# A change to a kernel

A Trainium2 kernel in raw Bass. Each change is traced through the code before it is run; then its result is given, and at the end why.

## The inputs

From the reference program:

~~~python
D_MODEL = 1024
BATCH = 1
SEQ = 256
DEPTH = 2
CTX_LEN = 256
GRID_W = 64
MLA_HEADS = 8
QK_NOPE_DIM = 64
QK_ROPE_DIM = 32
QK_HEAD_DIM = QK_NOPE_DIM + QK_ROPE_DIM
V_HEAD_DIM = 64
Q_LORA_RANK = 256
KV_LORA_RANK = 128
MLA_OUT = MLA_HEADS * V_HEAD_DIM
CONV_DIM = 512
CONV_K = 3
IN_SPLITS = [Q_LORA_RANK,
             Q_LORA_RANK + KV_LORA_RANK,
             Q_LORA_RANK + KV_LORA_RANK + QK_ROPE_DIM,
             Q_LORA_RANK + KV_LORA_RANK + QK_ROPE_DIM + CONV_DIM,
             Q_LORA_RANK + KV_LORA_RANK + QK_ROPE_DIM + 2 * CONV_DIM]
D_IN = Q_LORA_RANK + KV_LORA_RANK + QK_ROPE_DIM + 3 * CONV_DIM
KV_COL_START = Q_LORA_RANK
KV_COL_END = Q_LORA_RANK + KV_LORA_RANK + QK_ROPE_DIM
MIX_WIDTH = MLA_OUT + CONV_DIM
D_FF = 2816
N_MOD = 9
ROPE_BASE = 10000.0
EPS = 1e-6
Q_BLOCK = 128
ATTN_SCALE = 1.0 / math.sqrt(QK_HEAD_DIM)
DEPTH_2 = 1
D_MIX = D_MODEL
ML_HEADS = 4
ML_HEAD_DIM = 128
ML_WIDTH = ML_HEADS * ML_HEAD_DIM
HG_HEADS = 4
CONV_W = 3
def setup_inputs(seed=0):
    out = dict(first_inputs(seed))
    for name, value in second_inputs(seed + 1).items():
        if name != "x":
            out[name + "_2"] = value
    return out
def setup_inputs(seed=0):
    import zlib
    import numpy as np
    out = dict(_drawn_inputs(seed))
    spreads = {}
    factors = {'ctx': 3.245,
     'b_ada': 3.037,
     'q_norm_w': 8.0,
     'kv_norm_w': 8.0,
     'norm1_w_2': 2.976,
     'mlstm_norm_w_2': 14.704,
     'hgrn_lb_logits_2': 8.0,
     'hgrn_norm_w_2': 3.113,
     'norm2_w_2': 6.541}
    for name, (base, spread) in spreads.items():
        noise = np.random.default_rng([zlib.crc32(name.encode()), seed]).standard_normal(out[name].shape)
        drawn = base * np.exp(spread * noise) if base else spread * noise
        out[name] = __import__('jax').numpy.asarray(drawn.astype(out[name].dtype))
    for name, factor in factors.items():
        out[name] = (out[name] * factor).astype(out[name].dtype)
    return out
~~~

## The kernel

This version passes the check below. Parts that the changes do not touch are left out, as marked.

~~~python
from contextlib import ExitStack
import numpy as np
import concourse.bass as bass
from concourse import mybir
F32 = mybir.dt.float32
F32R = mybir.dt.float32r
U32 = mybir.dt.uint32
ACT = mybir.ActivationFunctionType
ALU = mybir.AluOpType
AX_X = mybir.AxisListType.X
P = 128
D = 1024
KC = D // P
CTX, LAT = 256, 256
T = CTX + LAT
FF = 2816
FC = FF // P
DEPTH = 2
N_MOD, N_MOD_2 = 9, 6
HEADS, NOPE, ROPE, VD = 8, 64, 32, 64
# ... lines 21 to 23 left out
GRID = 64
# ... lines 25 to 31 left out
N_SCALED = 3
MH = 4
MSCALE = P ** -0.5
# ... lines 35 to 53 left out
UP = FC
GROUPS = (KC, KC, FC - 2 * KC)
# ... lines 56 to 120 left out
def build_program(nc, stream, sides_in, columns_in, cond_in, x_in, ctx2_in, params_in, consts_in, out, until=None):
    with ExitStack() as stack:
        def sb(name, shape):
            return stack.enter_context(nc.sbuf_tensor(name, shape, F32))
        raw = [sb(f"raw{s}", [P, KC, UNIT]) for s in range(RING)]
        x = sb("x", [P, KC, T])
        squares = sb("squares", [P, 4, T])
# ... lines 128 to 137 left out
        gates = sb("gates", [P, KC, 2])
# ... lines 139 to 141 left out
        scaled, rms = scratch[:, 0:N_SCALED, :], scratch[:, N_SCALED, :]
        column_products = [scratch[:, 2 * c:2 * c + 2, :].rearrange("p a t -> p (a t)") for c in range(2)]
        shift_strip = sb("shift_strip", [P, KC, 36])
        w_hi = stack.enter_context(nc.sbuf_tensor("w_hi", [P, 2, KC, P], F32R))
        w_lo = stack.enter_context(nc.sbuf_tensor("w_lo", [P, 2, KC, P], F32R))
        with ExitStack() as shared:
            h_hi = shared.enter_context(nc.sbuf_tensor("h_hi", [P, KC, T], F32R))
            h_lo = shared.enter_context(nc.sbuf_tensor("h_lo", [P, KC, T], F32R))
            hidden_hi = shared.enter_context(nc.sbuf_tensor("hidden_hi", [P, FC, T], F32R))
            hidden_lo = shared.enter_context(nc.sbuf_tensor("hidden_lo", [P, FC, T], F32R))
        h = sb("h", [P, 2 * KC, T])
        arena = sb("arena", [P, 2 * FC, T])
        bank = [stack.enter_context(nc.psum_tensor(f"bank{b}", [P, 512], F32)) for b in range(8)]
        sems = {}
        def sem(name):
            if name not in sems:
                sems[name] = stack.enter_context(nc.semaphore(name))
            return sems[name]
# ... lines 160 to 176 left out
        unit_begun = sem("unit_begun")
        half_begun = sem("half_begun")
        half_high = sem("half_high")
        half_ready = sem("half_ready")
        loaded = sem("inputs_loaded")
        x_updated = sem("x_updated")
# ... lines 183 to 188 left out
        NORM_AT = {name: n for n, (name, _, _) in enumerate(NORMS)}
        UPDATED = {name: updates for name, updates, _ in NORMS}
        START = {name: t0 for name, _, t0 in NORMS}
        OUT_BANK = (2, 3, 6, 7, 0, 1, 2, 3)
        PAIR_BANKS = ((0, 1), (2, 3), (6, 7))
        ROW_BANK, TURN_BANK = 4, 5
        TURNED_BANK = (6, 7, 0, 1)
# ... lines 196 to 212 left out
        def raw_parts(name, kc=KC):
# ... lines 214 to 216 left out
        THEN = {"norm20": ("in0", 0), "norm30": ("up20", 0), "norm11": ("up11", 0), "norm21": ("in1", 0), "norm31": ("up21", 0)}
        TAIL = FC - KC
        areas = [((lambda kc: h_hi[:, kc, :]), (lambda kc: h_lo[:, kc, :])),
# ... lines 220 to 231 stand in the diff
        def raw_units(name):
            return 0 if name not in DELAYED else FIRST_RAW if name == "norm10" else RAW_UNITS
        BIAS_BANK = 5
# ... lines 235 to 248 left out
        IN_BANK = (0, 1, 2, 3) + (6, 7, 2, 3) * 3
# ... lines 250 to 253 left out
        class Chain:
# ... lines 255 to 262 left out
            def link(self, instruction):
                self.wait(self.mark(instruction))
# ... lines 265 to 324 left out
        HALVES_BEFORE_UP = DEPTH * (2 * (2 * UP + 8 * len(GROUPS)) + 16 + 8) + 1 + len(HALVES_B) + 8
        gate_h = column_slots.rearrange("p s (k t) -> p (s k) t", t=LAT)
        DECAY_STEPS = (16, 17, 18, 19)
        V_HALVES = [n for n, (name, _) in enumerate(HALVES_B) if name.endswith("_v")]
        WIDE = ("ml_k", "hg_zf", "hg_zb", "ml_v", "hg_v")
        HG_STAGES = ["diagonal"] + list(range(LEVELS + 1))
        N_TAPS = 2 * 8
        acc_b = [[arena[:, 6 + 2 * e + part, 0:LAT] for part in range(2)] for e in range(3)]
        product_b = [arena[:, 12 + e, 0:LAT] for e in range(3)]
        gate_bank = [bank[4 + e][:, 0:LAT] for e in range(2)]
        border_squares = [arena[:, kc, 0:CTX] for kc in range(KC)]
        ctx_h = [arena[:, KC + kc, 0:CTX] for kc in range(KC)]
        ctx_rms, ctx_rinv, rms_row = arena[:, 2 * KC, 0:CTX], arena[:, 2 * KC + 1, 0:CTX], arena[0:1, 2 * KC + 2, 0:CTX]
        CTX_SQUARES, CTX_RMS, CTX_RINV, CTX_SCALED, CTX_HIGH, CTX_LOW = 1, 11, 12, 13, 15, 16
        CTX_SUM = 5
        def later(n):
            return not (isinstance(n, int) and n == 0)
        def spread(j, rows):
            return const("ident", j, 1, rows=rows).broadcast_to([rows, P])
        def lat_valid(direction, c):
# ... lines 345 to 364 left out
        def _(sp):
# ... lines 366 to 369 left out
            for n in range(n_units):
                if n >= RING:
                    sp.wait_ge(unit_begun, n + 2 - RING)
# ... lines 373 to 405 left out
        def _(pe):
            class At:
                half, turned, norms, delayed, biased = 0, 0, 0, 0, 0
            def side_sum(j):
# ... lines 410 to 419 left out
                for kc in range(KC):
                    g = 32 * (kc % 4)
                    last = nc.tensor.matmul(bank[ROW_BANK][g:g + 32, 0:UNIT], cond[:, kc, strip], side_raw[j][:, kc, :],
                                            start=pos == 0 and kc < 4, stop=pos == len(BATCHES[b]) - 1 and kc >= 4,
                                            skip_group_check=True)
# ... lines 425 to 437 left out
            def split_product(acc, half, operand, chunks, first_chunk=0, begins_unit=False, start=True, stop=True):
                pe.wait_ge(half_high, half + 1)
                buffer = At.half % 2
                hi, lo = operand
                for kc in range(chunks):
                    for n, v in enumerate((hi, lo)):
                        last = nc.tensor.matmul(acc, w_hi[:, buffer, kc, :], v(first_chunk + kc), start=start and kc == n == 0,
                                                stop=False)
                        if kc == 0 and n == 0:
                            last.then_inc(half_begun, 1)
                        if kc == 0 and n == 1 and begins_unit:
                            last.then_inc(unit_begun, 1)
                pe.wait_ge(half_ready, half + 1)
                for kc in range(chunks):
                    last = nc.tensor.matmul(acc, w_lo[:, buffer, kc, :], hi(first_chunk + kc), start=False,
# ... lines 453 to 458 stand in the diff
                    for sub, kc in ((0, step), (1, step - 2)):
                        if not 0 <= kc < KC:
                            continue
                        if kc == 0:
                            pe.wait_ge(half_ready, At.half + sub + 1)
                        if sub == 0:
                            await_chunk("h_high", kc)
                        hi, lo = operands[sub]
                        for n, (w, v) in enumerate(((w_hi, hi), (w_lo, hi), (w_hi, lo))):
                            if sub == 0 and n == 2:
                                await_chunk("h_ready", kc)
                            last[sub] = nc.tensor.matmul(accs[sub], w[:, (At.half + sub) % 2, kc, :], v(kc), start=kc == n == 0,
                                                         stop=kc == KC - 1 and n == 2)
                            if kc == n == 0 and sub < units:
                                last[sub].then_inc(unit_begun, 1)
                            if sub == 1 and step == KC - 1 and n == 0:
                                last[sub].then_inc(half_begun, 1)
                At.half += 2
                return last
            def normed(t0, area=0):
                hi, lo = areas[area]
                return (lambda kc: hi(kc)[:, t0:]), (lambda kc: lo(kc)[:, t0:])
# ... lines 481 to 496 left out
            def first_unit(unit, accs, at):
                hi, lo = normed(0, RAW_AREA["norm10"])
                if unit == FIRST_RAW - 1:
                    pe.wait_ge(sem("scale_moved"), 1)
                for sub in range(2):
                    pe.wait_ge(half_high, At.half + 1)
                    buffer = At.half % 2
# ... lines 504 to 529 left out
            def raw_unit(name, unit, accs, start, marks, at):
                n, t0, k = NORM_AT[name], START[name], DELAYED.index(name)
                hi, lo = normed(start, RAW_AREA[name])
                for sub in range(2):
                    pe.wait_ge(half_high, At.half + 1)
                    buffer = At.half % 2
# ... lines 536 to 580 left out
            def joined_sums(kc):
# ... lines 582 to 585 left out
                for tc in range((T - first) // P):
                    last = nc.tensor.matmul(bank[JOINED_BANK][:, 2 * tc:2 * tc + 2], squares[:, kc % 4, first + tc * P:first + (tc + 1) * P],
                                            sum_weights[:, kc, :], start=kc == tc == 0, stop=kc == KC - 1, skip_group_check=True)
                    if kc == KC - 1 and tc == 0:
                        last.then_inc(half_begun, 1)
                last.then_inc(sem("square_added"), 1)
            def joined_spread(name, to):
                chunks = (T - START[name]) // P
                first = chunks if name == "final1" else 0
                pe.wait_ge(sem("diag_ready"), diags_before("final1") + chunks * (2 if name == "final1" else 1))
# ... lines 596 to 599 left out
            def norm_sum(name):
                n, t0 = NORM_AT[name], START[name]
                pe.wait_ge(sem("side_done"), At.turned)
                for k, part in enumerate((square_sum, squares[:, 2, :], squares[:, 3, :])):
# ... lines 604 to 607 left out
                    for tc in range((T - t0) // P):
                        last = nc.tensor.matmul(bank[SUM_BANK][:, tc:tc + 1], part[:, t0 + tc * P:t0 + (tc + 1) * P], ones[:, 0:1],
                                                start=k == tc == 0, stop=k == 2, skip_group_check=True)
                        if k == tc == 0 and joint(name):
                            last.then_inc(half_begun, 1)
# ... lines 613 to 617 left out
            def swiglu(name, norm, norm_after):
                f, t0 = FFNS.index(name), START[norm]
                operand = normed(t0, OPERAND_AREA[norm])
                def pair(p):
                    j, at = p % PAIRS, AT[f"up{name}", p]
                    pe.wait_ge(sem("pair_moved"), p + (UP * f + 1))
                    full_wait(pe, at)
                    accs = [bank[PAIR_BANKS[j][gv]][:, 0:T - t0] for gv in range(2)]
                    if p < raw_units(norm) and norm == "norm10":
                        first_unit(p, accs, at)
                        return
                    if p < raw_units(norm):
                        raw_unit(norm, p, accs, t0, (None, sem("pair_ready")), at)
                        return
                    if p == raw_units(norm) and norm in DELAYED:
                        await_chunk("h_ready", KC - 1)
                    if p == 0:
# ... lines 635 to 641 stand in the diff
                for p in range(UP):
                    pair(p)
                pe.wait_ge(sem("pair_moved"), UP * f + UP + 1)
                down(name, f"ffn{name}", UP * f, t0, norm_after)
            def down(name, update, hidden_before, t0, norm_after):
                before = KC * BANKED.index(update)
                operand = (lambda kc: hidden_parts(name, kc)[0][:, t0:]), (lambda kc: hidden_parts(name, kc)[1][:, t0:])
                for j in range(4 * len(GROUPS)):
                    at = AT[f"down{name}", j]
                    g, pair_of_chunks = j % len(GROUPS), j // len(GROUPS)
                    full_wait(pe, at)
                    if name == "21" and j == CTX_SUM:
                        pe.wait_ge(sem("ctx_added"), KC - 1)
                        nc.tensor.matmul(bank[SUM_BANK][:, 0:CTX], ones, border_squares[0], start=True, stop=True)\
                            .then_inc(sem("ctx_summed"), 1)
                    pe.wait_ge(sem("hidden_ready"), hidden_before + min(KC * (g + 1), FC) if j < len(GROUPS) else hidden_before + FC)
                    if j == 3 * len(GROUPS):
                        pe.wait_ge(x_updated, before_updates(update) + 2)
                    if norm_after == "final1" and g == 2 and j > len(GROUPS):
                        for kc in (2 * pair_of_chunks - 2, 2 * pair_of_chunks - 1):
# ... lines 662 to 669 stand in the diff
                    joined_sums(KC - 2)
                    joined_sums(KC - 1)
                    At.norms = NORM_AT["norm_a"] + 1
                    joined_spread("norm_a", FACTOR_BANK)
                elif norm_after not in DELAYED:
                    norm_sum(norm_after)
            def out_product(name, update, t0, norm_after, await_chunk=None):
# ... lines 677 to 690 stand in the diff
                tag, t0 = f"mix{i}", CTX if i == DEPTH - 1 else 0
                def await_chunk(part, kc):
                    pe.wait_ge(sem(part), h_before(f"norm2{i}") + kc + 1)
# ... lines 694 to 702 left out
                for n in range(16):
# ... lines 704 to 715 left out
                    if n == 4:
                        await_chunk("h_ready", KC - 1)
# ... lines 718 to 734 left out
                for n, (what, j) in enumerate(HEAD_STEPS):
                    acc = bank[IN_BANK[8 + n % 4]]
# ... lines 737 to 744 left out
                    if what == "value":
                        parts = 2 if j == 0 else 1
                        for q in range(parts):
                            some = slice(q * (T // parts), (q + 1) * (T // parts))
                            last = nc.tensor.matmul(acc[:, some], latent[:, 2, j * P:(j + 1) * P], w_v[:, some], start=True, stop=True,
                                                    skip_group_check=True)
# ... lines 751 to 791 left out
                            pe.wait_ge(sem("attended"), seen(i) // 2 + r - 1)
# ... lines 793 to 804 left out
                pe.wait_ge(sem("attended"), seen(i) // 2 + len(units) // 2)
                pe.wait_ge(sem("conv_out"), 4 * i + 4)
                out_product(f"out{i}", tag, t0, f"norm3{i}")
            def projections():
                def await_chunk(part, kc):
# ... lines 810 to 978 left out
            pe.sem_inc(sem("pair_moved"), 3)
# ... lines 980 to 993 left out
                            lambda part, kc: pe.wait_ge(sem("mixed_b" if part == "h_ready" else "out_high"), kc + 1))
                conv_ffn()
        @block.scalar
        def _(act):
# ... lines 998 to 1028 left out
                        nc.scalar.activation(border_squares[kc], x[:, kc, 0:CTX], ACT.Square).then_inc(sem("ctx_squared"), 1)
# ... lines 1030 to 1032 left out
                        .then_inc(sem("ctx_rms"), 1)
# ... lines 1034 to 1100 left out
            def modulate(name, kc):
                hi = areas[OPERAND_AREA[name]][0]
# ... lines 1103 to 1107 left out
                if kc > 0:
                    act.wait_ge(sem("h_lat_ready"), h_before(name) + kc)
                    own.wait(own.n - (1 if kc < KC and t0 == 0 else 0))
                    nc.scalar.activation(hi(kc - 1)[:, t0:], scaled[:, (kc - 1) % N_SCALED, t0:], ACT.Copy).then_inc(sem("h_high"), 1)
# ... lines 1112 to 1133 left out
            def joined_norm():
                chunks = (T - START["final1"]) // P
# ... lines 1136 to 1140 left out
                nc.scalar.activation(norm_rms[:, 0:chunks], sums[:, 1, :], ACT.Sqrt, bias=eps_squared, scale=1.0 / D).then_inc(sem("rms_ready"), 1)
                act.sem_inc(sem("square_ready"), KC)
                nc.scalar.activation(norm_rms[:, chunks:2 * chunks], sums[:, 0, :], ACT.Sqrt, bias=const("eps"), scale=1.0 / D)\
                    .then_inc(sem("rms_ready"), 1)
                convert(AT["gate", 0], 0)
# ... lines 1146 to 1148 left out
                for kc in range(KC):
                    act.wait_ge(sem("h_lat_ready"), h_before("norm_a") + kc + 1)
                    nc.scalar.activation(h_hi[:, kc, CTX:], gate_h[:, kc, :], ACT.Copy).then_inc(sem("h_high"), 1)
            def swiglu(name, norm_name, norm_after):
# ... lines 1153 to 1158 stand in the diff
                    act.wait_ge(sem("bias_moved"), DELAYED.index(norm_name) + 1)
                    for which, a, b in halves(norm_name):
                        last = nc.scalar.activation(squares[:, p, a:b], squares[:, p, a:b], ACT.Silu, bias=delayed_bias[p][0][which])
                        own.mark(last) if which else None
                    own.wait(own.n)
                    last.then_inc(sem("silu_ready"), 1)
                def high(p, j):
                    act.wait_ge(sem("pair_moved"), p + (UP * f + 4))
                    nc.scalar.activation(hidden_parts(name, p)[0][:, t0:], squares[:, j, t0:], ACT.Copy).then_inc(sem("hidden_high"), 1)
# ... lines 1168 to 1220 left out
            def mla_and_conv(i):
# ... lines 1222 to 1242 left out
                for n, (what, j) in enumerate(HEAD_STEPS):
# ... lines 1244 to 1246 left out
                    acc = bank[IN_BANK[8 + n % 4]]
# ... lines 1248 to 1442 left out
                        act.wait_ge(sem("product_b"), p + 1)
# ... lines 1444 to 1451 left out
                        act.wait_ge(sem("product_b"), p + 2)
                    nc.scalar.activation(gate_bank[p % 2], acc_b[j][0], ACT.Silu).then_inc(sem("gate_b"), 1)
                def high(p, j):
                    act.wait_ge(sem("product_b"), p + 4)
# ... lines 1456 to 1488 left out
        def _(dve):
# ... lines 1490 to 1492 left out
            def convert(at, sub, chunks=KC):
                buffer = At.half % 2
# ... lines 1495 to 1546 left out
            def raw_low(name, kc):
                for k, (which, a, b) in enumerate(halves(name)):
                    hi, lo = (part(kc)[:, a:b] for part in areas[RAW_AREA[name]])
# ... lines 1550 to 1552 left out
            def add_square(name, kc):
# ... lines 1554 to 1556 left out
                nc.vector.tensor_tensor(square_sum[:, t0:], square_sum[:, t0:], squares[:, kc % 4, t0:], ALU.add).then_inc(sem("square_added"), 1)
# ... lines 1558 to 1561 left out
            def operand_step(name, kc):
                t0, before = START[name], h_before(name)
                hi, lo = areas[OPERAND_AREA[name]]
                if kc < KC:
                    if kc >= N_SCALED:
                        dve.wait_ge(sem("h_ready"), before + kc - N_SCALED + 1)
                    nc.vector.tensor_tensor(scaled[:, kc % N_SCALED, t0:], x[:, kc, t0:], norm_scale[:, t0:], ALU.mult)\
                        .then_inc(sem("h_scaled"), 1)
                if 1 <= kc <= KC:
                    dve.wait_ge(sem("h_scaled"), before + kc)
                    s, b = modulation(name, kc - 1, 0)
                    target = scaled[:, (kc - 1) % N_SCALED, CTX:]
                    nc.vector.tensor_scalar(target, target, s, b, ALU.mult, ALU.add).then_inc(sem("h_lat_ready"), 1)
# ... lines 1575 to 1581 stand in the diff
                convert(first, 0)
                for kc in range(KC):
                    raw_low(name, kc)
                convert(first, 1)
# ... lines 1586 to 1622 left out
            def norm(name, then=None):
                n, t0 = NORM_AT[name], START[name]
                chunks = (T - t0) // P
# ... lines 1626 to 1634 left out
                if name.startswith("final"):
                    for kc in range(KC):
                        nc.vector.scalar_tensor_tensor(x[:, kc, t0:], x[:, kc, t0:], param(name, kc, 1), factor,
                                                       ALU.mult, ALU.mult).then_inc(x_updated, 1)
# ... lines 1639 to 1641 left out
                for kc in range(KC + 2):
                    if kc < KC:
                        target = gate_h[:, kc, :]
                        nc.vector.tensor_tensor(target, x[:, kc, t0:], factor, ALU.mult).then_inc(sem("h_scaled"), 1)
                    if 1 <= kc <= KC:
                        dve.wait_ge(sem("h_scaled"), before + kc)
                        s, b = modulation(name, kc - 1, 0)
                        target = gate_h[:, kc - 1, :]
                        nc.vector.tensor_scalar(target, target, s, b, ALU.mult, ALU.add)\
                            .then_inc(sem("h_lat_ready"), 1)
                    if kc >= 2:
# ... lines 1653 to 1655 left out
                        hi, lo = areas[OPERAND_AREA[name]]
                        nc.vector.tensor_tensor(lo(c)[:, t0:], gate_h[:, c, :], hi(c)[:, t0:].bitcast(F32), ALU.subtract)\
                            .then_inc(sem("h_ready"), 1)
            def joined_norm():
                n, chunks = NORM_AT["final1"], (T - START["final1"]) // P
                for part in range(2):
                    some = slice(part * chunks, (part + 1) * chunks)
                    dve.wait_ge(sem("rms_ready"), n + part + 1)
                    nc.vector.reciprocal(norm_rinv[:, some], norm_rms[:, some]).then_inc(sem("diag_ready"), chunks)
# ... lines 1665 to 1667 left out
                before, hi, lo = h_before("norm_a"), *areas[OPERAND_AREA["norm_a"]]
                for kc in range(KC + 2):
                    if kc < KC:
                        nc.vector.tensor_tensor(gate_h[:, kc, :], x[:, kc, CTX:], bank[FACTOR_BANK][:, 0:LAT], ALU.mult).then_inc(sem("h_scaled"), 1)
                    if 1 <= kc <= KC:
                        dve.wait_ge(sem("h_scaled"), before + kc)
                        s, b = modulation("norm_a", kc - 1, 0)
                        nc.vector.tensor_scalar(gate_h[:, kc - 1, :], gate_h[:, kc - 1, :], s, b, ALU.mult, ALU.add).then_inc(sem("h_lat_ready"), 1)
                    if kc >= 2:
                        c = kc - 2
                        dve.wait_ge(sem("h_high"), before + c + 1)
                        nc.vector.tensor_tensor(lo(c)[:, CTX:], gate_h[:, c, :], hi(c)[:, CTX:].bitcast(F32), ALU.subtract).then_inc(sem("h_ready"), 1)
            def final_update(kc):
                dve.wait_ge(sem("rinv_spread"), NORM_AT["norm_a"] + 1)
                nc.vector.scalar_tensor_tensor(x[:, kc, CTX:], x[:, kc, CTX:], param("final1", kc, 1), bank[FINAL_BANK][:, 0:LAT],
                                               ALU.mult, ALU.mult).then_inc(x_updated, 1)
# ... lines 1684 to 1689 stand in the diff
                def delayed_products(p=0):
                    dve.wait_ge(sem("pair_ready"), UP * f + p + 1)
                    nc.vector.tensor_tensor(squares[:, p, t0:], bank[PAIR_BANKS[p][0]][:, 0:T - t0], norm_scale[:, t0:], ALU.mult)\
                        .then_inc(sem("gate_scaled"), 1)
                    own.link(nc.vector.tensor_tensor(squares[:, 3, t0:], bank[PAIR_BANKS[p][1]][:, 0:T - t0], norm_scale[:, t0:], ALU.mult))
                def delayed_product(p=0):
                    dve.wait_ge(sem("bias_moved"), DELAYED.index(norm_name) + 1)
                    dve.wait_ge(sem("silu_ready"), UP * f + p + 1)
                    for which, a, b in halves(norm_name):
                        last = nc.vector.scalar_tensor_tensor(squares[:, p, a:b], squares[:, 3, a:b], delayed_bias[p][1][which],
                                                              squares[:, p, a:b], ALU.add, ALU.mult)
                        own.mark(last) if which else None
                    own.wait(own.n)
# ... lines 1703 to 1710 stand in the diff
                elif norm_name in DELAYED:
                    delayed_norm(norm_name, *(AT[f"up{name}", p] for p in range(3)))
                else:
                    convert(AT[f"up{name}", 1], 0)
                for p in range(1, UP):
# ... lines 1716 to 1729 left out
                    if p + 1 < UP:
                        convert(AT[f"up{name}", p + 1], 0)
                    else:
                        convert(AT[f"down{name}", 0], 0, GROUPS[0])
                    rest(p - 1, (p - 1) % PAIRS)
                    columns(f"up{name}", p)
                last = (UP - 1, (UP - 1) % PAIRS)
                return (lambda: product(*last)), (lambda: rest(*last))
# ... lines 1738 to 1743 stand in the diff
                                                              gates[:, kc, which:which + 1], x[:, kc, start:start + CTX],
                                                              ALU.mult, ALU.add)
                last.then_inc(x_updated, 1)
            def context_norm(n):
                if n == CTX_RINV:
                    factors(2, 0, ("norm_a",))
                    own.link(nc.vector.tensor_tensor(scales[:, :, 0], scales[:, :, 0], param("final1"), ALU.mult))
                    dve.wait_ge(sem("ctx_rms"), 1)
                    own.link(nc.vector.reciprocal(ctx_rinv, ctx_rms))
                if 0 <= n - CTX_SCALED < KC:
                    kc = n - CTX_SCALED
                    nc.vector.tensor_tensor(ctx_h[kc], x[:, kc, 0:CTX], ctx_rinv, ALU.mult).then_inc(sem("ctx_scaled"), 1)
# ... lines 1756 to 1811 left out
            def mla_and_conv(i):
                tag, t0 = f"mix{i}", CTX if i == DEPTH - 1 else 0
                def delayed_latents(u=0):
                    dve.wait_ge(sem("latent_sum"), 4 * i + 2 * u + 2)
                    for sub in range(2):
                        c, first = 2 * u + sub, t0 if u == 0 else 0
                        target = latent[:, c, :] if c < 3 else q_heads[:, HEADS, :]
# ... lines 1819 to 1847 left out
                def rope_products(j):
                    acc = bank[IN_BANK[8 + j % 4]][:, CTX - t0:T - t0]
# ... lines 1850 to 1884 left out
                for n in range(len(units) + 5):
# ... lines 1886 to 1898 left out
                    if 0 <= m < len(units) and m % 2:
                        hd, tc, _ = units[m]
                        dve.wait_ge(sem("attend_sum"), seen(i) // 2 + m // 2 + 1)
                        numerator, inverse = (bank[m // 2 % 2][:, k * P:(k + 1) * P] for k in range(2))
                        spread_, out_ = (attended_parts[:, m // 2 % 2, k, :] for k in range(2))
                        own.link(nc.vector.tensor_copy(spread_, inverse))
# ... lines 1905 to 1916 stand in the diff
                nc.vector.tensor_tensor(small[:, 56:64].rearrange("p (d c) -> p d c", d=2), logits[:, :, 0, :], logits[:, :, 1, :],
                                        ALU.subtract).then_inc(sem("bound_logits"), 1)
            def segments(a, backwards):
                v = a.rearrange("p (s t) -> p s t", s=2)
                return v[:, :, ::-1] if backwards else v
            def gate_rows(part):
                g, log_f, forward, backward = squares[:, 3, :], gate_tmp[0], gate_tmp[1], gate_tmp[2]
                sums = [forward[0:MH, :], backward[0:MH, :]]
                u_back = arena[0:MH, 43, :]
# ... lines 1926 to 1956 left out
            def qk_conv(group, c):
# ... lines 1958 to 1960 left out
                for source, target, rows, cols in windows:
                    source, target = (a.rearrange("p (r c) -> p r c", c=cols) for a in (source, target))
# ... lines 1963 to 2019 left out
            def hgrn():
# ... lines 2021 to 2028 left out
                def update(what, level):
# ... lines 2030 to 2033 left out
                    for d in range(2):
                        target, half = (hg_queries[d], 1 - d) if what == "query" else (hg_keys[d], d)
# ... lines 2036 to 2066 left out
            def mlstm():
# ... lines 2068 to 2127 left out
                def gated(part, hd):
                    if part == "hg":
                        out_, gate, weight, turned = hg_out, g_gate, "hg_norm", bank[6 + hd // 2][:, hd % 2 * LAT:(hd % 2 + 1) * LAT]
                        dve.wait_ge(sem("hg_turned"), hd // 2 * 2 + 2)
                        dve.wait_ge(sem("hg_gate_moved"), hd + 1)
                    else:
                        out_, gate, weight, turned = ml_out, o_gate, "ml_norm", bank[TURNED_BANK[hd]][:, 0:LAT]
                        dve.wait_ge(sem("ml_turned"), hd + 1)
                    nc.vector.scalar_tensor_tensor(out_[:, hd, :], turned, param(weight, hd, 1), gate[:, hd, :], ALU.mult, ALU.mult)                        .then_inc(sem(f"{part}_gated"), 1)
# ... lines 2137 to 2157 left out
                    gated("ml", hd)
                    if hd:
                        out_rest(MH + hd - 1)
                out_rest(2 * MH - 1)
# ... lines 2162 to 2168 stand in the diff
                    dve.wait_ge(sem("up_moved"), p + 1)
                    for tap, (ro, co), (ri, ci) in taps(ROWS, GRID):
                        for part in range(2):
                            source = bank[PAIR_BANKS[j][part]][:, 0:LAT].rearrange("p (r c) -> p r c", c=GRID)
                            acc = acc_b[j][part].rearrange("p (r c) -> p r c", c=GRID)
                            w = param("ffn_conv", tap * 2 * FC + part * FC + p, 1)
                            if k >= 2:
                                dve.wait_ge(sem("tap"), p * N_TAPS + (k - 1))
                            nc.vector.scalar_tensor_tensor(acc[:, ro, co], source[:, ri, ci], w, acc[:, ro, co], ALU.mult, ALU.add)\
                                .then_inc(sem("tap"), 1)
                            k += 1
                def product(p, j):
                    dve.wait_ge(sem("tap"), p * N_TAPS + N_TAPS)
                    dve.wait_ge(sem("gate_b"), p + 1)
                    dve.wait_ge(sem("hidden_ready"), p + (UP * len(FFNS) - 2))
                    nc.vector.tensor_tensor(product_b[j], gate_bank[p % 2], acc_b[j][1], ALU.mult).then_inc(sem("product_b"), 1)
# ... lines 2185 to 2191 stand in the diff
                convolve(1, 1)
                product(0, 0)
                for p in range(UP - 2):
                    if p == UP - 3:
                        At.half += 2 * UP
                        dve.wait_ge(half_ready, At.half)
# ... lines 2198 to 2267 left out
                        pool.wait_ge(sem("ctx_squared"), kc + 1)
# ... lines 2269 to 2287 left out
    def put(name, value, rows=P):
# ... lines 2289 to 2314 left out
    def put(name, value, first_row=0):
# ... lines 2316 to 2321 left out
    axis, half = ROPE // 2, ROPE // 4
# ... lines 2323 to 2331 left out
        low = d % axis < half
# ... lines 2333 to 2417 left out
~~~

## The check

Each version is built for the chip and then run in the instruction-level simulator with its race detector on. The run must end, and the outputs must be finite and agree with the reference within bounds. A version can fail by a data race, a semaphore race, a deadlock, NaN or inf, wrong values, a read of memory that it has not written, or a refusal by the build. The simulator fills memory that was never written with NaN and refuses most reads of bytes that still belong to an earlier tile.

## Change 1, to the kernel above

~~~diff
--- before.py
+++ after.py
@@ -220,12 +220,23 @@
                  ((lambda kc: hidden_hi[:, TAIL + kc, :]), (lambda kc: hidden_lo[:, TAIL + kc, :]))]
         OPERAND_AREA = {"norm10": 1, "norm20": 0, "norm30": 0, "norm11": 1, "norm21": 0, "norm31": 0, "norm_a": 0, "norm_b": 0}
         RAW_AREA = {"norm10": 0, "norm20": 1, "norm30": 1, "norm11": 0, "norm21": 1, "norm31": 1}
+        PAIRED_FFNS, PAIRED_UPDATES = ("21", ""), ("mix1", "ffn21", "mix_b", "ffn_b")
+        beside = (lambda kc: h_hi[:, kc, CTX:]), (lambda kc: h_hi[:, kc, 0:CTX])
         SPILLS = {"10": True, "20": False, "11": True, "21": False, "": False}
         def hidden_parts(name, p):
             if SPILLS[name] and p >= TAIL:
                 return h_hi[:, p - TAIL, :], h_lo[:, p - TAIL, :]
             return hidden_hi[:, p, :], hidden_lo[:, p, :]
+        def hidden_low(name, p, t0):
+            if name in PAIRED_FFNS:
+                return hidden_hi[:, p, 0:CTX]
+            return hidden_parts(name, p)[1][:, t0:]
+        def low(name, kc, t0):
+            if name == "norm31":
+                return h_hi[:, kc, 0:CTX]
+            return areas[OPERAND_AREA[name]][1](kc)[:, t0:]
         RAW_UNITS, FIRST_RAW = 2, 3
+        value_parts = [squares[:, 3, 0:CTX], squares[:, 3, CTX:]]
         unit_bias = small[:, 84:84 + 4 * FIRST_RAW].rearrange("p (s c) -> p s c", s=2)
         delayed_bias = [[[unit_bias[:, sub, 2 * u + which:2 * u + which + 1] for which in range(2)] for sub in range(2)]
                         for u in range(FIRST_RAW)]
@@ -453,6 +464,22 @@
                                             stop=stop and kc == chunks - 1)
                 At.half += 1
                 return last
+            def paired_product(acc, half, both, chunks, first_chunk=0, begins_unit=False, start=True, stop=True):
+                pe.wait_ge(half_high, half + 1)
+                buffer = At.half % 2
+                for kc in range(chunks):
+                    last = nc.tensor.matmul(acc[:, :], w_hi[:, buffer, kc, :], both(first_chunk + kc), start=start and kc == 0,
+                                            stop=False, skip_group_check=True)
+                    if kc == 0:
+                        last.then_inc(half_begun, 1)
+                    if kc == 1 and begins_unit:
+                        last.then_inc(unit_begun, 1)
+                pe.wait_ge(half_ready, half + 1)
+                for kc in range(chunks):
+                    last = nc.tensor.matmul(acc[:, CTX:], w_lo[:, buffer, kc, :], both(first_chunk + kc)[:, CTX:], start=False,
+                                            stop=stop and kc == chunks - 1, skip_group_check=True)
+                At.half += 1
+                return last
             def joint_product(accs, operands, await_chunk, units=1):
                 last = [None, None]
                 for step in range(KC + 2):
@@ -635,7 +662,10 @@
                         _, last = joint_product(accs, [operand] * 2, await_chunk)
                     else:
                         for gv in range(2):
-                            last = split_product(accs[gv], At.half, operand, KC, begins_unit=gv == 0)
+                            if t0:
+                                last = paired_product(bank[PAIR_BANKS[j][gv]], At.half, lambda kc: h_hi[:, kc, :], KC, begins_unit=gv == 0)
+                            else:
+                                last = split_product(accs[gv], At.half, operand, KC, begins_unit=gv == 0)
                     last.then_inc(sem("pair_ready"), 1)
                 def await_chunk(part, kc):
                     pe.wait_ge(sem(part), h_before(norm) + kc + 1)
@@ -662,8 +692,12 @@
                             joined_sums(kc)
                     for sub in range(2):
                         c = 2 * pair_of_chunks + sub
-                        last = split_product(bank[OUT_BANK[c]][:, 0:T - t0], At.half, operand, GROUPS[g], KC * g, sub == 0,
-                                             g == 0, g == len(GROUPS) - 1)
+                        if name in PAIRED_FFNS:
+                            last = paired_product(bank[OUT_BANK[c]], At.half, lambda kc: hidden_hi[:, kc, :], GROUPS[g], KC * g, sub == 0,
+                                                  g == 0, g == len(GROUPS) - 1)
+                        else:
+                            last = split_product(bank[OUT_BANK[c]][:, 0:T - t0], At.half, operand, GROUPS[g], KC * g, sub == 0,
+                                                 g == 0, g == len(GROUPS) - 1)
                         if g == len(GROUPS) - 1:
                             last.then_inc(sem("acc_ready"), 1)
                 if norm_after == "final1":
@@ -677,14 +711,18 @@
                 for j in range(4):
                     full_wait(pe, AT[name, j])
                     if j == 0 and await_chunk:
-                        for last in joint_product([bank[OUT_BANK[sub]][:, 0:T - t0] for sub in range(2)], [normed(t0)] * 2, await_chunk):
+                        for last in joint_product([bank[OUT_BANK[sub]][:, CTX:] for sub in range(2)], [beside] * 2, await_chunk):
                             last.then_inc(sem("acc_ready"), 1)
                         continue
                     if j == 3:
                         pe.wait_ge(x_updated, before_updates(update) + 2)
                     for sub in range(2):
-                        split_product(bank[OUT_BANK[2 * j + sub]][:, 0:T - t0], At.half, normed(t0), KC, 0, sub == 0)\
-                            .then_inc(sem("acc_ready"), 1)
+                        acc = bank[OUT_BANK[2 * j + sub]]
+                        if t0:
+                            last = paired_product(acc, At.half, lambda kc: h_hi[:, kc, :], KC, 0, sub == 0)
+                        else:
+                            last = split_product(acc[:, :], At.half, normed(t0), KC, 0, sub == 0)
+                        last.then_inc(sem("acc_ready"), 1)
                 if norm_after not in DELAYED:
                     norm_sum(norm_after)
             def mla_and_conv(i):
@@ -1153,6 +1191,12 @@
                 f, t0 = FFNS.index(name), START[norm_name]
                 def silu(p, j):
                     act.wait_ge(sem("pair_ready"), p + (UP * f + 1))
+                    if t0:
+                        for part, target in enumerate((squares[:, j, 0:t0], value_parts[p % 2])):
+                            nc.scalar.activation(target, bank[PAIR_BANKS[j][part]][:, 0:t0], ACT.Copy).then_inc(sem("part_copied"), 1)
+                        act.wait_ge(sem("parts_joined"), p - RAW_UNITS + 1)
+                        nc.scalar.activation(squares[:, j, t0:], squares[:, j, t0:], ACT.Silu).then_inc(sem("silu_ready"), 1)
+                        return
                     nc.scalar.activation(squares[:, j, t0:], bank[PAIR_BANKS[j][0]][:, 0:T - t0], ACT.Silu).then_inc(sem("silu_ready"), 1)
                 def delayed_silu(p=0):
                     act.wait_ge(sem("gate_scaled"), sum(raw_units(other) for other in DELAYED_FFN[:DELAYED_FFN.index(norm_name)]) + p + 1)
@@ -1575,7 +1619,7 @@
                 if kc >= 2:
                     c = kc - 2
                     dve.wait_ge(sem("h_high"), before + c + 1)
-                    nc.vector.tensor_tensor(lo(c)[:, t0:], scaled[:, c % N_SCALED, t0:], hi(c)[:, t0:].bitcast(F32), ALU.subtract)\
+                    nc.vector.tensor_tensor(low(name, c, t0), scaled[:, c % N_SCALED, t0:], hi(c)[:, t0:].bitcast(F32), ALU.subtract)\
                         .then_inc(sem("h_ready"), 1)
             def first_norm(first, second, third, fourth, scale_unit, finish_unit):
                 name = "norm10"
@@ -1684,6 +1728,16 @@
             def swiglu(name, norm_name):
                 f, t0 = FFNS.index(name), START[norm_name]
                 def product(p, j):
+                    if t0:
+                        gate, value = (bank[b][:, t0:] for b in PAIR_BANKS[j])
+                        dve.wait_ge(sem("part_copied"), 2 * (p - RAW_UNITS) + 1)
+                        nc.vector.tensor_tensor(squares[:, j, t0:], gate, squares[:, j, 0:t0], ALU.add).then_inc(sem("parts_joined"), 1)
+                        dve.wait_ge(sem("part_copied"), 2 * (p - RAW_UNITS) + 2)
+                        own.link(nc.vector.tensor_tensor(value_parts[p % 2], value, value_parts[p % 2], ALU.add))
+                        dve.wait_ge(sem("silu_ready"), p + (UP * f + 1))
+                        nc.vector.tensor_tensor(squares[:, j, t0:], squares[:, j, t0:], value_parts[p % 2], ALU.mult)\
+                            .then_inc(sem("pair_moved"), 1)
+                        return
                     dve.wait_ge(sem("silu_ready"), p + (UP * f + 1))
                     nc.vector.tensor_tensor(squares[:, j, t0:], squares[:, j, t0:], bank[PAIR_BANKS[j][1]][:, 0:T - t0], ALU.mult)\
                         .then_inc(sem("pair_moved"), 1)
@@ -1703,8 +1757,8 @@
                     last.then_inc(sem("pair_moved"), 1)
                 def rest(p, j):
                     dve.wait_ge(sem("hidden_high"), p + (UP * f + 1))
-                    hi, lo = hidden_parts(name, p)
-                    nc.vector.tensor_tensor(lo[:, t0:], squares[:, j, t0:], hi[:, t0:].bitcast(F32), ALU.subtract)\
+                    hi = hidden_parts(name, p)[0]
+                    nc.vector.tensor_tensor(hidden_low(name, p, t0), squares[:, j, t0:], hi[:, t0:].bitcast(F32), ALU.subtract)\
                         .then_inc(sem("hidden_ready"), 1)
                 if norm_name == "norm10":
                     first_norm(*(AT[f"up{name}", p] for p in range(4)), delayed_products, delayed_product)
@@ -1738,6 +1792,15 @@
             def update_chunk(name, kc, t0):
                 dve.wait_ge(sem("acc_ready"), KC * BANKED.index(name) + kc + 1)
                 acc = bank[OUT_BANK[kc]]
+                if name in PAIRED_UPDATES:
+                    tokens = x[:, kc, CTX:]
+                    for part in range(2) if name != "mix_b" or kc >= 2 else (1,):
+                        last = nc.vector.scalar_tensor_tensor(tokens, acc[:, part * CTX:(part + 1) * CTX], gates[:, kc, 0:1], tokens,
+                                                              ALU.mult, ALU.add)
+                        if part == 0:
+                            own.link(last)
+                    last.then_inc(x_updated, 1)
+                    return
                 for start, which in ((0, 1), (CTX, 0)):
                     if start >= t0:
                         last = nc.vector.scalar_tensor_tensor(x[:, kc, start:start + CTX], acc[:, start - t0:start - t0 + CTX],
@@ -1905,12 +1968,13 @@
                         own.link(nc.vector.tensor_tensor(out_, numerator, spread_, ALU.mult))
                         high = h_hi[:, hd // 2, tc * P:(tc + 1) * P]
                         own.link(nc.vector.tensor_copy(high, out_))
-                        nc.vector.tensor_tensor(h_lo[:, hd // 2, tc * P:(tc + 1) * P], out_, high.bitcast(F32),
-                                                ALU.subtract).then_inc(sem("attended"), 1)
+                        rest = h_hi[:, hd // 2, tc * P - CTX:(tc + 1) * P - CTX] if t0 else h_lo[:, hd // 2, tc * P:(tc + 1) * P]
+                        nc.vector.tensor_tensor(rest, out_, high.bitcast(F32), ALU.subtract).then_inc(sem("attended"), 1)
                     if n in CONV_STEPS[i]:
                         c = CONV_STEPS[i].index(n)
                         dve.wait_ge(sem("conv_high"), 4 * i + c + 1)
-                        nc.vector.tensor_tensor(h_lo[:, 4 + c, t0:], squares[:, c, t0:], h_hi[:, 4 + c, t0:].bitcast(F32), ALU.subtract)\
+                        rest = h_hi[:, 4 + c, 0:CTX] if t0 else h_lo[:, 4 + c, :]
+                        nc.vector.tensor_tensor(rest, squares[:, c, t0:], h_hi[:, 4 + c, t0:].bitcast(F32), ALU.subtract)\
                             .then_inc(sem("conv_out"), 1)
             def bounds_of_decay():
                 logits = param("lb").rearrange("p (d l c) -> p d l c", d=2, l=2)
@@ -2162,7 +2226,7 @@
             def out_rest(j):
                 source = hg_out[:, j, :] if j < MH else ml_out[:, j - MH, :]
                 dve.wait_ge(sem("out_high"), j + 1)
-                nc.vector.tensor_tensor(h_lo[:, j, CTX:], source, h_hi[:, j, CTX:].bitcast(F32), ALU.subtract).then_inc(sem("mixed_b"), 1)
+                nc.vector.tensor_tensor(h_hi[:, j, 0:CTX], source, h_hi[:, j, CTX:].bitcast(F32), ALU.subtract).then_inc(sem("mixed_b"), 1)
             def conv_ffn():
                 def convolve(p, j):
                     k = 0
@@ -2185,7 +2249,7 @@
                 def rest(p, j):
                     dve.wait_ge(sem("product_b"), p + 4)
                     dve.wait_ge(sem("hidden_high"), p + (UP * len(FFNS) + 1))
-                    nc.vector.tensor_tensor(hidden_lo[:, p, CTX:], product_b[j], hidden_hi[:, p, CTX:].bitcast(F32), ALU.subtract)\
+                    nc.vector.tensor_tensor(hidden_hi[:, p, 0:CTX], product_b[j], hidden_hi[:, p, CTX:].bitcast(F32), ALU.subtract)\
                         .then_inc(sem("hidden_ready"), 1)
                 dve.sem_inc(sem("product_b"), 3)
                 convolve(0, 0)
~~~

### Trace

**Step 1. The hunks in order.**
- Setup: adds `PAIRED_FFNS` ("21", ""), `PAIRED_UPDATES`, `beside`, `hidden_low`, `low` and `value_parts`. Low halves move from `hidden_lo`/`h_lo` columns CTX: to `hidden_hi`/`h_hi` columns 0:CTX.
- PE: `paired_product` runs a 512-column w_hi matmul, then a w_lo matmul into columns CTX:.
- PE swiglu: pairs with t0 nonzero use it, on `PAIR_BANKS`.
- PE down: "21" and "" use `hidden_hi[:, kc, :]`, on `OUT_BANK`.
- PE out_product: joint product with `beside` into CTX:, otherwise paired for t0.
- ACT silu: copies both ctx parts out of PSUM, using `part_copied` and `parts_joined`.
- DVE operand_step: target becomes `low(...)`.
- DVE product: adds the parts, then multiplies.
- DVE rest: target becomes `hidden_low`.
- DVE update_chunk: two accumulations into x[:, kc, CTX:].
- DVE attention and conv rests: target `h_hi[..., 0:CTX]`.
- DVE out_rest and conv_ffn rest: targets `h_hi[:, j, 0:CTX]` and `hidden_hi[:, p, 0:CTX]`.

**Step 2. Is `paired_product` right in arithmetic and flags?**
The moving operand is 512 columns, [low | high], and the output is 512 fp32, which is exactly one 2 KiB bank. Columns 0:256 gather w_hi·lo and columns 256:512 gather w_hi·hi. The second loop adds w_lo·hi to 256:512. The first matmul, kc == 0, has start and covers the whole bank, so no stale bits remain. `half_begun` fires at kc 0 and `unit_begun` at kc 1, one increment each as in `split_product`. The last group has 22 − 16 = 6 chunks, so kc 1 exists. The sum of both parts equals the former three terms.

**Step 3. The swiglu "21" handshake.**
RAW_UNITS is 2. At p = 2, ACT copies the gate into `squares[:, 2, 0:256]` and the value into `squares[:, 3, 0:256]`, so `part_copied` is 2. DVE waits for 1, adds the gate, and sets `parts_joined` to 1. ACT waits for 2 − 2 + 1 = 1. DVE waits for 2 and adds the value. At p = 21 the waits are 39 and 40, and `parts_joined` 20, matching twenty units. Each side waits only on earlier work of the other, provided that ACT's silu and DVE's product alternate as `silu_ready` already needed. While DVE reads the gate bank, ACT reads the other bank of the pair, so there is no bank collision. DVE reads the value bank only after the second copy.

**Step 4. Reuse of `value_parts`.**
`delayed_product(1)` reads `squares[:, 3, 256:]`, and p = 3 writes it from ACT. By its `pair_moved` wait alone, `pair_ready` for p = 3 implies only that product 0 moved. ACT's `high(1)`, which waits for product 1, would order it if it precedes silu(3); those loop lines are left out. This stays unsettled but is not needed below.

**Step 5. update_chunk and the joint start.**
For "mix_b" with kc < 2, only part 1 is used. That matches the joint product, which writes only `bank[...][:, CTX:]`. Other chunks use both parts, linked by `own.link`, so the read-after-write on `tokens` is held by a completion wait. START and BANKED names are partly unseen, but the list ("mix1", "ffn21", "mix_b", "ffn_b") agrees with the paired producers.

**Step 6. Legality.**
`h_hi` and `hidden_hi` are F32R, as the old low targets were. `low`, `hidden_low` and both `rest` targets are 256 columns wide, the same as their sources. For tc = 2 and 3, `tc * P - CTX` gives 0 and 128. These are sound.

**Step 7. Are columns 0:CTX of `hidden_hi` free in FFN 21?**
The allocation decides this. `h_hi`, `h_lo`, `hidden_hi` and `hidden_lo` are allocated inside `with ExitStack() as shared`, which then closes. After that come `h = sb("h", [P, 2 * KC, T])` and `arena = sb("arena", [P, 2 * FC, T])`. By size, `h` is 16·512·4 = 32768 bytes, the same as `h_hi` plus `h_lo`. `arena` is 44·512·4 = 90112 bytes, the same as `hidden_hi` plus `hidden_lo`. Nothing is allocated between them. So `arena[:, k]` for k < 22 occupies the bytes of `hidden_hi[:, k]`, and k ≥ 22 those of `hidden_lo`.

The unchanged lines place these tiles there:
- `border_squares = [arena[:, kc, 0:CTX] ...]` lies on `hidden_hi[:, 0..7, 0:256]`.
- `ctx_h` lies on `hidden_hi[:, 8..15, 0:256]`.
- `ctx_rms` and `ctx_rinv` lie on chunks 16 and 17, and `rms_row` on chunk 18.

They fitted because FFN 21 worked with t0 = CTX and left columns 0:CTX unused. After the change `hidden_low("21", p, t0)` writes exactly those bytes, and `paired_product` reads them as operands.

**Step 8. Do the two uses overlap in time?**
The context norm runs inside down "21": `if name == "21" and j == CTX_SUM`, with CTX_SUM = 5, waits `ctx_added` ≥ 7. It then multiplies `ones` by `border_squares[0]`. Thus before PE reaches j = 5, ACT has written `border_squares[kc]` with `ACT.Square` for all eight chunks. Pool, which waits `ctx_squared` ≥ kc + 1, has taken part in the sum ending in `border_squares[0]`.

Down's j runs 0..11 with g = j % 3. Group 0, chunks 0..7, is read at j = 0, 3, 6 and 9, all 512 columns. At j = 6 and 9, the left halves of chunks 0..7 are therefore no longer the hidden low part but squares of x. This holds on every schedule.

**Step 9. Is it also unordered?**
The j = 3 reads of `hidden_hi[:, 0, 0:256]` by PE precede its only printed wait on `ctx_added`. Pool's printed wait at this place is `ctx_squared`, which concerns ACT, not PE. PE's reads at j = 3 wait only on weight loading, `half_high`, `half_ready`, `hidden_ready` and `x_updated`, all from other engines' work. Nothing printed holds Pool's accumulation into chunk 0 away from those reads, nor ACT's squares of chunks 0..7 away from reads in flight at j = 0 or 3. ACT's converts wait for a half's first matmul (`half_begun`), which fires at kc = 0, before chunks 1..7 of that half have been read. The guards of lines 998 to 1027 and 2198 to 2267 are left out. They were written when PE did not read these bytes as FFN operands in this phase. The later `ctx_h` write by DVE, `tensor_tensor(ctx_h[kc], ...)` with `ctx_scaled`, falls on chunks 8..15, read as groups 1 and 2. It shows no wait for PE either.

**Step 10. The same in block b's FFN.**
`acc_b` is `arena[:, 6 + 2e + part, 0:LAT]` and `product_b` is `arena[:, 12 + e, 0:LAT]`, which are chunks 6..14. The new `rest` writes `hidden_hi[:, p, 0:CTX]`. At p = 6 this overwrites `acc_b[0][0]`, and at p = 12 `product_b[0]`. Later convolutions in turn destroy the low parts already stored in 6..14. ACT reads `acc_b[j][0]` in its Silu while DVE may write there. This is a second fault of the same kind.

**Step 11. Weighing.**
The product arithmetic and new semaphore counts hold. The fault is aliasing of `arena` with the new low-half storage. It corrupts values for certain, and it also puts ACT and Pool writes beside PE reads with no ordering, first in down "21". A race detector should report that while running, before any output is compared. The forecast is a data race, with wrong values as the alternative should left-out guards order each pair.

Verdict before the run: it fails with a data race (chance of passing: 4 in 100).

### Result

The version failed with a data race.

~~~text
RaceCondition: Single-core race (core 0)
WRITE(arena) without proper synchronization with prior op READ(hidden_hi) which is PE instruction #7292, but this WRITE is only synchronized with PE instructions through #7291.
Prior Instruction I-9407 :  PE Matmult out=[dt.float32@bank3_set:[[512, 128], [1, 512]]] in=[dt.float32r@hidden_hi_set+512:[[11264, 128], [1, 512]], dt.float32r@w_hi_set+1152:[[2048, 128], [1, 128]]] start_tensor_calc=False stop_tensor_calc=False tile_size=(128, 128) tile_position=(0, 0) 
Current Instruction I-15281 : ACT Activation out=[dt.float32@arena_set+512:[[22528, 128], [1, 256]]] in=[dt.float32@x_set+512:[[4096, 128], [1, 256]], 0, 1, 0] func=ActivationFunctionType.Square  update:S[ctx_squared]++1
~~~

## Trying a fix

Steps 7 to 9 found it. The WRITE(arena) is ACT's Square into border_squares[1], arena_set+512; the prior READ is PE #7292 of hidden_hi chunk 1 into bank3, down "21", j = 0. half_begun orders only #7291. Step 10's acc_b and product_b share the slip; FC-shifted rows cure both.

~~~diff
--- before.py
+++ after.py
@@ -341,10 +341,10 @@
         HG_STAGES = ["diagonal"] + list(range(LEVELS + 1))
         N_TAPS = 2 * 8
-        acc_b = [[arena[:, 6 + 2 * e + part, 0:LAT] for part in range(2)] for e in range(3)]
-        product_b = [arena[:, 12 + e, 0:LAT] for e in range(3)]
+        acc_b = [[arena[:, FC + 6 + 2 * e + part, 0:LAT] for part in range(2)] for e in range(3)]
+        product_b = [arena[:, FC + 12 + e, 0:LAT] for e in range(3)]
         gate_bank = [bank[4 + e][:, 0:LAT] for e in range(2)]
-        border_squares = [arena[:, kc, 0:CTX] for kc in range(KC)]
-        ctx_h = [arena[:, KC + kc, 0:CTX] for kc in range(KC)]
-        ctx_rms, ctx_rinv, rms_row = arena[:, 2 * KC, 0:CTX], arena[:, 2 * KC + 1, 0:CTX], arena[0:1, 2 * KC + 2, 0:CTX]
+        border_squares = [arena[:, FC + kc, 0:CTX] for kc in range(KC)]
+        ctx_h = [arena[:, FC + KC + kc, 0:CTX] for kc in range(KC)]
+        ctx_rms, ctx_rinv, rms_row = arena[:, FC + 2 * KC, 0:CTX], arena[:, FC + 2 * KC + 1, 0:CTX], arena[0:1, FC + 2 * KC + 2, 0:CTX]
         CTX_SQUARES, CTX_RMS, CTX_RINV, CTX_SCALED, CTX_HIGH, CTX_LOW = 1, 11, 12, 13, 15, 16
         CTX_SUM = 5
~~~

Adding FC = 22 puts the context tiles on rows 22 to 40 and the convolution tiles on rows 28 to 36, all in hidden_lo's left columns, which FFN "21" and the last FFN no longer read. No storage or count is added, since arena has 44 rows. The remaining risk is a left-out tenant of those rows, or of h_hi columns 0:CTX, through its alias h. A pass is somewhat likelier than not. Chance of passing: 66 in 100.

The patched version passed the check.

The run confirms that moving all five printed definitions removes the reported race and leaves no other that the check sees; the patched version was not run on a chip. The patch cures the fault by separating the bytes, and gives up no overlap and no part of the change. The moves of `acc_b` and `product_b` were not tested alone. The forecast's "no longer read" is false: before change 1, FFN "21" with t0 = CTX read only columns CTX: of `hidden_lo`, and the last FFN's `rest` wrote its low parts only there, so neither FFN had used the left columns. That `half_begun` is what orders ACT rests on left-out lines.

## Why change 1 failed

The deciding rule comes from the code and the message: an operand must keep its bytes until its last read. Before change 1, the columns kept the two apart, since FFN "21" used only CTX: and the scratch only 0:CTX.

A chip would be harmed: the bytes are the same, and ordering the first read would not help, because group 0 is read again at j = 6 and 9, after its low parts have been overwritten.

The trace in hindsight. The forecast of a data race was right. Steps 7 to 9 decided it: the alias, the repeated reads of group 0, and `half_begun` firing at kc 0. That ACT's converts wait on `half_begun` is a guess from left-out lines; the message's #7291 fits it.

Step 6 is false in "`low`, `hidden_low` and both `rest` targets are 256 columns wide": with t0 = 0 the first two and the convolution's `rest` are 512 wide, and the attention `rest` is 128. Step 9 is false in "chunks 8..15, read as groups 1 and 2": those are group 1 only, while group 2 is chunks 16 to 21, where `ctx_rms`, `ctx_rinv` and `rms_row` lay. Step 9 is also false in listing `x_updated` among the waits of PE's reads at j = 3: `down` waits for it only at `j == 3 * len(GROUPS)`, which is j = 9. The conclusion does not rest on these.

Step 10's second fault, in `acc_b` and `product_b`, was never reported by a run; the patched version moves both by FC and lacks it. Step 4's doubt rests on left-out lines; the patched version keeps the printed lines in question and raised no race.

To carry over. When a change starts using columns of a buffer that were idle, list every tensor allocated over the same bytes after a closed allocation scope. For each, check both the column ranges and the time until the operand's last repeated read.
